# Winograd up-projection: operand scratch moved into the residual tiles, and the first products of five column blocks issued between and after the last second-norm column steps

A Trainium2 kernel in Tile, reviewed for correctness before it was run.

## The reference

~~~python
import math
import jax, jax.numpy as jnp
from jax import lax
import numpy as np
D_MODEL = 1024
BATCH = 1
SEQ = 1024
DEPTH = 1
D_MIX = D_MODEL
D_SSM = D_MIX // 2
SSM_GROUP = 16
N_SSM_GROUPS = D_SSM // SSM_GROUP
SSM_STATE = 64
N_DIR = 2
D_FOURIER = D_MIX - D_SSM
N_FOURIER_HEADS = 4
FOURIER_HEAD_DIM = D_FOURIER // N_FOURIER_HEADS
D_FF = 2816
CONV_WIDTH = 3
RMS_EPS = 1e-6
DT_MIN = 1e-3
DT_MAX = 1e-1
kernel_name = "hymba_style_s5_fnet_convffn_encoder"
def rmsnorm(x, g):
    xf = x.astype(jnp.float32)
    y = xf * lax.rsqrt(jnp.mean(xf * xf, axis=-1, keepdims=True) + RMS_EPS)
    return (y * g.astype(jnp.float32)).astype(x.dtype)
def _ssm_combine(left, right):
    a_l, b_l = left
    a_r, b_r = right
    return a_r * a_l, a_r * b_l + b_r
def s5_direction(uf, lam_re, lam_im, log_dt, b_re, b_im, c_re, c_im, reverse):
    f32 = jnp.float32
    lam = lax.complex(lam_re.astype(f32), lam_im.astype(f32))
    dt = jnp.exp(log_dt.astype(f32))[:, None]
    lam_bar = jnp.exp(lam * dt)
    b = lax.complex(b_re.astype(f32), b_im.astype(f32))
    b_bar = ((lam_bar - 1.0) / lam)[..., None] * b
    c = lax.complex(c_re.astype(f32), c_im.astype(f32))
    bu = jnp.einsum('gph,blgh->blgp', b_bar, uf)
    a = jnp.broadcast_to(lam_bar, (1, uf.shape[1]) + lam_bar.shape)
    _, states = lax.associative_scan(_ssm_combine, (a, bu), reverse=reverse, axis=1)
    return jnp.einsum('ghp,blgp->blgh', c, states).real
def s5_mixer(u, lam_re, lam_im, log_dt, b_re, b_im, c_re, c_im, d_skip, w_glu, b_glu):
    bsz, L, _ = u.shape
    uf = u.astype(jnp.float32)
    ug = uf.reshape(bsz, L, N_SSM_GROUPS, SSM_GROUP)
    y = (s5_direction(ug, lam_re[0], lam_im[0], log_dt[0], b_re[0], b_im[0], c_re[0], c_im[0], False)
         + s5_direction(ug, lam_re[1], lam_im[1], log_dt[1], b_re[1], b_im[1], c_re[1], c_im[1], True))
    y = (y.reshape(bsz, L, D_SSM) + d_skip.astype(jnp.float32) * uf).astype(u.dtype)
    z = jax.nn.gelu(y)
    return z * jax.nn.sigmoid(z @ w_glu + b_glu)
def fourier_mixer(v, w_fourier):
    bsz, L, _ = v.shape
    vh = v.astype(jnp.float32).reshape(bsz, L, N_FOURIER_HEADS, FOURIER_HEAD_DIM)
    mixed = jnp.fft.fft2(vh, axes=(1, 3), norm='ortho').real.astype(v.dtype)
    out = jnp.einsum('blhc,hcd->blhd', mixed, w_fourier)
    return out.reshape(bsz, L, D_FOURIER)
def conv_ffn(h, w_up, conv_w, conv_b, w_down):
    L = h.shape[1]
    up = h @ w_up
    half = CONV_WIDTH // 2
    padded = jnp.pad(up, ((0, 0), (half, half), (0, 0)))
    conv = conv_b
    for k in range(CONV_WIDTH):
        conv = conv + conv_w[k] * padded[:, k:k + L]
    gate, val = jnp.split(conv, 2, axis=-1)
    return (jax.nn.gelu(gate) * val) @ w_down
def setup_inputs(seed: int = 0) -> dict:
    key = jax.random.key(seed)
    ks = jax.random.split(key, 24)
    f32 = jnp.float32
    G, P, H = N_SSM_GROUPS, SSM_STATE, SSM_GROUP
    def nrm(k, shape, scale):
        return jax.random.normal(k, shape, f32) * scale
    x = jax.random.normal(ks[0], (BATCH, SEQ, D_MODEL), f32)
    g_mix = 1.0 + nrm(ks[1], (DEPTH, D_MODEL), 0.02)
    w_in = nrm(ks[2], (DEPTH, D_MODEL, D_MIX), D_MODEL ** -0.5)
    ssm_lam_re = -0.5 * jnp.exp(nrm(ks[3], (DEPTH, N_DIR, G, P), 0.05))
    n_idx = jnp.arange(P, dtype=f32)
    ssm_lam_im = math.pi * n_idx + nrm(ks[4], (DEPTH, N_DIR, G, P), 0.01)
    ssm_log_dt = jax.random.uniform(ks[5], (DEPTH, N_DIR, G), f32,
                                    math.log(DT_MIN), math.log(DT_MAX))
    b_scale = (2.0 * H) ** -0.5
    ssm_b_re = nrm(ks[6], (DEPTH, N_DIR, G, P, H), b_scale)
    ssm_b_im = nrm(ks[7], (DEPTH, N_DIR, G, P, H), b_scale)
    c_scale = P ** -0.5
    ssm_c_re = nrm(ks[8], (DEPTH, N_DIR, G, H, P), c_scale)
    ssm_c_im = nrm(ks[9], (DEPTH, N_DIR, G, H, P), c_scale)
    ssm_d = nrm(ks[10], (DEPTH, D_SSM), 1.0)
    w_glu = nrm(ks[11], (DEPTH, D_SSM, D_SSM), D_SSM ** -0.5)
    b_glu = nrm(ks[12], (DEPTH, D_SSM), 0.02)
    w_fourier = nrm(ks[13], (DEPTH, N_FOURIER_HEADS, FOURIER_HEAD_DIM, FOURIER_HEAD_DIM),
                    FOURIER_HEAD_DIM ** -0.5)
    w_out = nrm(ks[14], (DEPTH, D_MIX, D_MODEL), D_MIX ** -0.5)
    g_ffn = 1.0 + nrm(ks[15], (DEPTH, D_MODEL), 0.02)
    w_up = nrm(ks[16], (DEPTH, D_MODEL, 2 * D_FF), D_MODEL ** -0.5)
    conv_w = nrm(ks[17], (DEPTH, CONV_WIDTH, 2 * D_FF), CONV_WIDTH ** -0.5)
    conv_b = nrm(ks[18], (DEPTH, 2 * D_FF), 0.02)
    w_down = nrm(ks[19], (DEPTH, D_FF, D_MODEL), D_FF ** -0.5)
    g_final = 1.0 + nrm(ks[20], (D_MODEL,), 0.02)
    return {
        "x": x, "g_mix": g_mix, "w_in": w_in,
        "ssm_lam_re": ssm_lam_re, "ssm_lam_im": ssm_lam_im, "ssm_log_dt": ssm_log_dt,
        "ssm_b_re": ssm_b_re, "ssm_b_im": ssm_b_im, "ssm_c_re": ssm_c_re, "ssm_c_im": ssm_c_im,
        "ssm_d": ssm_d, "w_glu": w_glu, "b_glu": b_glu, "w_fourier": w_fourier,
        "w_out": w_out, "g_ffn": g_ffn, "w_up": w_up, "conv_w": conv_w, "conv_b": conv_b,
        "w_down": w_down, "g_final": g_final,
    }
def reference(x, g_mix, w_in, ssm_lam_re, ssm_lam_im, ssm_log_dt, ssm_b_re, ssm_b_im,
              ssm_c_re, ssm_c_im, ssm_d, w_glu, b_glu, w_fourier, w_out, g_ffn, w_up,
              conv_w, conv_b, w_down, g_final):
    h = x
    for i in range(DEPTH):
        xn = rmsnorm(h, g_mix[i])
        proj = xn @ w_in[i]
        u = proj[..., :D_SSM]
        v = proj[..., D_SSM:]
        y_ssm = s5_mixer(u, ssm_lam_re[i], ssm_lam_im[i], ssm_log_dt[i], ssm_b_re[i],
                         ssm_b_im[i], ssm_c_re[i], ssm_c_im[i], ssm_d[i], w_glu[i], b_glu[i])
        y_fft = fourier_mixer(v, w_fourier[i])
        h = h + jnp.concatenate([y_ssm, y_fft], axis=-1) @ w_out[i]
        h = h + conv_ffn(rmsnorm(h, g_ffn[i]), w_up[i], conv_w[i], conv_b[i], w_down[i])
    return rmsnorm(h, g_final)
_drawn_inputs = setup_inputs
def setup_inputs(seed=0):
    import zlib
    import numpy as np
    out = dict(_drawn_inputs(seed))
    spreads = {}
    factors = {'g_mix': 4.707,
     'ssm_lam_re': 8.0,
     'b_glu': 8.0,
     'g_ffn': 4.033,
     'conv_b': 4.046,
     'g_final': 2.95}
    for name, (base, spread) in spreads.items():
        noise = np.random.default_rng([zlib.crc32(name.encode()), seed]).standard_normal(out[name].shape)
        drawn = base * np.exp(spread * noise) if base else spread * noise
        out[name] = __import__('jax').numpy.asarray(drawn.astype(out[name].dtype))
    for name, factor in factors.items():
        out[name] = (out[name] * factor).astype(out[name].dtype)
    return out
~~~

## The kernel before

This version passed the check below.

Parts that the change does not touch are left out, as marked.

~~~python
import math
from contextlib import ExitStack
import numpy as np
import concourse.bass as bass
import concourse.tile as tile
from concourse import mybir
from concourse.masks import make_identity
from concourse._compat import with_exitstack
F32 = mybir.dt.float32
F32R = mybir.dt.float32r
I32 = mybir.dt.int32
BF16 = mybir.dt.bfloat16
AF = mybir.ActivationFunctionType
ALU = mybir.AluOpType
PSUM = bass.MemoryType.PSUM
DRAM = bass.MemoryType.DRAM
P = 128
L = 1024
D = 1024
NS = 8
NCH = 128
D_FF = 2816
NFF = D_FF // P
G = 32
EPS = 1e-6
MAGIC = 12582912.0
LA = 4
NBM = 3
NTM = 2
NWP = 5
NSPLIT = 9
NTAB = 1026
NT4 = 9
MODE = "x"
ON = {
    "V":
        "cb01 cb11 cb23 cb32 cb33 pa00 pa01 pa10 pa100 pa101 pa11 pa110 pa120 pa121 pa130 pa131 pa140 pa141 pa151 pa20 "
        "pa21 pa30 pa40 pa41 pa51 pa60 pa61 pa70 pa71 pa81 pa91 pb00 pb110 pb121 pb130 pb140 pb141 pb150 pb151 pb20 "
        "pb30 pb41 pb50 pb60 pb70 pb71 pb80 pb90 ph4 ra10 ra101 ra11 ra130 ra140 ra150 ra21 ra31 ra40 ra41 ra51 ra60 "
        "ra61 ra71 ra81 ta10 ta11 ta140 ta150 ta20 ta21 ta31 ta80 tc00 tc110 tc120 tc130 tc131 tc50 tc61 tc81 td100 "
        "td11 td111 td131 td141 td151 td21 td30 td40 td50 td60 td61 td70 td80 td90 tw00 tw10 tw11 tw150 tw40 tw51 tw70 "
        "tw71 tw81 vv10 vv20 win00 win31 win40 win70 wo100 wo102 wo103 wo110 wo113 xa11 xa110 xa111 xa120 xa130 xa140 "
        "xa150 xa151 xa50 xa51 xa61 xa70 xa71 xa80 xa91 xm00 xm01 xm10 xm101 xm11 xm111 xm121 xm141 xm20 xm21 xm30 xm31 "
        "xm40 xm41 xm50 xm51 xm60 xm61 xm71 xm81 yl01 yl30 zl00 zl10 zl11 zl20 zl21 zl31 ",
    "G":
        "cb03 cb12 cb13 cb22 cb31 pa150 pa50 pa80 pa90 pb01 pb10 pb111 pb120 pb31 pb40 pb81 pb91 ph2 ra00 ra01 ra100 "
        "ra110 ra111 ra120 ra151 ra20 ra50 ra70 ta01 ta100 ta101 ta110 ta111 ta120 ta121 ta131 ta141 ta151 ta30 ta40 "
        "ta41 ta50 ta51 ta60 ta61 ta70 ta71 ta81 ta91 tc10 tc101 tc11 tc111 tc121 tc140 tc141 tc150 tc20 tc30 tc40 tc41 "
        "tc60 tc70 tc71 tc80 tc91 td00 td01 td10 td101 td110 td120 td121 td130 td140 td150 td20 td41 td51 td91 tw01 "
        "tw100 tw101 tw110 tw111 tw120 tw121 tw130 tw131 tw140 tw141 tw151 tw20 tw21 tw30 tw31 tw60 tw61 tw80 tw91 vv00 "
        "vv01 vv21 win10 win11 win20 win41 win51 win60 win71 wo101 xa00 xa01 xa10 xa100 xa101 xa121 xa131 xa141 xa20 "
        "xa30 xa31 xa41 xa60 xa81 xa90 xm100 xm110 xm120 xm130 xm131 xm140 xm150 xm151 xm70 xm91 yl00 yl10 yl11 yl20 "
        "yl31 zl01 zl30 ",
    "AV":
        "ns2 ",
    "FG":
        "ns5 ",
}
OPT = {key: eng for eng, keys in ON.items() for key in keys.split()}
SEQ = (
    "LG N:0 LX:1 LX:2 LX:3 LW:0 LX:4 LX:5 PR LX:6 N:1 N:2 PO N:3 LX:7 LW:1 N:4 IF N:5 N:6 PH PT:4 U:0:0 PW N:7 PT:2 "
    "GS RC CR GO ME RB P:0 U:1:0 OM:3 U:0:1 P:2 OM:1 LU:0 I:0 OM:0 T:0 U:1:1 P:1 P:3 I:1 P:4 I:2 T:1 U:3 S:0 O:0 "
    "T:3 S:1 U:2 T:2 LU:1 OM:2 T:4 P:5 I:3 T:5 I:4 S:2 O:1 P:6 S:3 OM:5 OM:4 I:5 T:6 VI:2 OM:6 S:4 T:7 O:2 O:3 VI:0 "
    "P:7 VI:3 P:8 FA:0 S:5 I:6 VI:1 O:4 P:9 S:6 LU:2 I:7 OM:7 P:10 O:5 S:7 T:8 F FB:0 FC:0 I:8 I:9 P:11 T:9 O:6 "
    "FA:1 FB:1 FC:1 S:8 OM:9 FA:2 LU:3 T:10 FB:2 O:7 OM:8 FA:3 HL:1 HL:0 T:11 HL:7 FC:2 P:12 T:12 FB:3 I:10 O:8 "
    "HL:4 OM:10 T:13 I:12 S:9 HL:6 I:11 FC:3 P:13 S:11 O:9 P:14 HL:2 WL:0 S:10 OM:11 OM:15 WB:0:1 WL:1 I:14 P:15 "
    "HL:3 T:14 I:13 OM:12 HL:5 T:15 O:10 S:12 S:13 I:15 O:11 OM:13 S:14 WB:0:5 S:15 WB:1:5 WB:0:0 ZS:2 ZS:1 WB:0:4 "
    "O:12 OM:14 O:13 O:14 WB:0:7 O:15 WB:1:4 WB:0:6 ZS:0 ZS:3 WB:0:3 WB:0:2 WB:1:3 WB:1:7 WB:1:2 WB:1:0 WB:1:1 "
    "WB:1:6 "
)
def bc(ap, axis, n):
# ... lines 72 to 76 left out
def encoder_block(
    ctx: ExitStack,
    tc: tile.TileContext,
    x, g_mix, w_in, lam_re, lam_im, log_dt, b_re, b_im, c_re, c_im,
    d_skip, w_glu, b_glu, w_four, w_out, g_ffn, w_up, conv_w, conv_b,
    w_down, g_final, hdft, dtab, alt, dmask, out,
    dbg=None,
):
    nc = tc.nc
    V, A, PE, GP = nc.vector, nc.scalar, nc.tensor, nc.gpsimd
    ps = ctx.enter_context(tc.tile_pool(name="ps", bufs=4, space=PSUM))
    dram = ctx.enter_context(tc.tile_pool(name="dram", bufs=1, space=DRAM))
    const = ctx.enter_context(tc.tile_pool(name="const", bufs=1))
    outer = ctx.enter_context(tc.tile_pool(name="outer", bufs=1))
    big_ = tc.tile_pool(name="big", bufs=1, side="right")
    big = big_.__enter__()
    def opt(key, default):
        v = OPT.get(key, default)
        return {"V": V, "G": GP}.get(v, v) if isinstance(v, str) else v
    chain = {}
    last_mm = [None]
    def bank(name):
        return ps.tile([P, 512], F32, name=name, tag="bank_a")
    def bank2(name):
        return ps.tile([P, 512], F32, name=name, tag="bank_b")
    def after(ins, prev):
        tc.add_manual_dep(
# ... lines 104 to 115 left out
    def t4(name, dt=F32, shape=(P, 1024)):
        return outer.tile(list(shape), dt, name=name, tag="t4", bufs=NT4)
    ident = const.tile([P, P], F32, name="ident")
    make_identity(nc, ident)
    def gbc(src, t, prev=None):
# ... lines 121 to 123 left out
        return t
    def split(dst_hi, dst_lo, src, eng=V):
        A.activation(dst_hi, src, AF.Copy)
        return eng.tensor_sub(dst_lo, src, dst_hi.bitcast(F32))
    st_chain = []
    def st_load(i):
        if st_chain:
            after(i, st_chain[-1])
        st_chain.append(i)
    def load_split(src, a, name, w=None, eng=V, g=None, geng=None):
        st = outer.tile([P, 512], F32, name=name + "_st", tag="st", bufs=5)
        sv = st.rearrange("p (a b) -> p a b", a=a) if a > 1 else st
        st_load(nc.sync.dma_start(sv, src))
        if g is not None:
            if geng == "A":
# ... lines 139 to 142 left out
        if w is None:
            w = outer.tile([P, 2, 512], F32R, name=name, tag="wp", bufs=NWP)
        split(w[:, 0], w[:, 1], st, eng)
        return w.rearrange("p t (a b) -> p t a b", a=a) if a > 1 else w
    def load_cols(src, c0, name, eng=(V, V), g=None, geng=(None, None)):
        v = src[:, c0:c0 + P].rearrange("(k p) c -> p k c", p=P)
        return [load_split(v[:, 4 * i:4 * i + 4], 4, f"{name}_{i}", eng=eng[i],
                           g=None if g is None else g[:, 4 * i:4 * i + 4], geng=geng[i]) for i in range(2)]
    def rstd_of(ss, name, parts=0):
        v = const.tile([P, 1], F32, name=name + "_v", tag="rs_v", bufs=2)
# ... lines 153 to 155 left out
        y = const.tile([P, 1], F32, name=name + "_y", tag="rs_y", bufs=2)
        t = const.tile([P, 1], F32, name=name + "_t", tag="rs_t", bufs=2)
# ... lines 158 to 162 left out
    def normed(src, gb, name, alloc):
        ss = const.tile([P, 1], F32, name=name + "_ss", tag="ss", bufs=2)
# ... lines 165 to 174 left out
    def transposed(xs, s, xh, xl, name, dg=None):
        for hf in range(2):
            pt = bank2(f"{name}_pt{hf}")
            for k in range(4):
                xk = xs[:, (4 * hf + k) * P:(4 * hf + k + 1) * P]
                if dg is None:
                    PE.transpose(pt[:, k * P:(k + 1) * P], xk, ident)
                else:
                    PE.matmul(pt[:, k * P:(k + 1) * P], xk, dg, start=True, stop=True)
            pv = pt.rearrange("p (k t) -> p k t", k=4)
            oh = xh[:, 4 * hf:4 * hf + 4, s * P:(s + 1) * P]
            ol = xl[:, 4 * hf:4 * hf + 4, s * P:(s + 1) * P]
            A.activation(oh, pv, AF.Copy)
            last = V.tensor_sub(ol, pv, oh.bitcast(F32))
        return last
    def proj(w, xh, xl, name, ns=(0, 1), pp=None, c0=0, c1=512, banks=bank):
        if pp is None:
            pp = {n: banks(f"{name}_{n}") for n in ns}
        for k in range(8):
            for wi, xx in ((0, xh), (0, xl), (1, xh)):
                for n in ns:
                    mm(pp[n][:, c0:c1], w[k // 4][:, wi, k % 4], xx[:, k, n * 512 + c0:n * 512 + c1],
                       start=(k == 0 and wi == 0 and xx is xh), stop=(k == 7 and wi == 1))
        return pp
    xv = x[0].rearrange("(c s) d -> s c d", s=NS)
    ov = out.rearrange("o (c s) d -> (o s) c d", s=NS)
    s5 = tc.tile_pool(name="s5", bufs=1)
    sp = s5.__enter__()
    def q(name, shape=(P, G), dt=F32, tag="q", bufs=13):
        return sp.tile(list(shape), dt, name=name, tag=tag, bufs=bufs)
    def keep(name, shape=(P, G), dt=F32):
        return sp.tile(list(shape), dt, name=name)
    NG = 2
    NB = G // NG
    W = 130
    xh = big.tile([P, 8, L], F32R, name="xh", tag="x32", bufs=2)
    xl = big.tile([P, 8, L], F32R, name="xl", tag="x32", bufs=2)
    xrs = [t4(f"xr{s}") for s in range(NS)]
    nc.sync.dma_start(xrs[0], xv[0])
    gm = t4("gm") if MODE == "x" else None
    prow = outer.tile([G, 512], F32, name="prow", tag="st", bufs=5).rearrange("g (a n) -> g a n", a=4)
    if MODE == "w":
# ... lines 217 to 221 left out
    def norm1(s):
        xr = xrs[s]
        ss = const.tile([P, 1], F32, name=f"n1_{s}_ss", tag="ss", bufs=2)
# ... lines 225 to 257 left out
    def params():
        V.tensor_copy(prow[:, 2].rearrange("g (d p) -> g d p", d=2), bc(ldt, 2, 64))
        pp = bank2("pp")
        if MODE == "w":
            PE.transpose(pp[:, 3 * G:3 * G + 8], prow[0:8, 3], ident[:8, :8])
# ... lines 263 to 288 left out
    def place(dst, src, fwd):
        for i in range(2):
            for half, r in ((slice(0, 64), fwd), (slice(64, 128), not fwd)):
                A.activation(part(dst, i)[half], grp(src[i][half, ::-1] if r else src[i][half]), AF.Copy)
    def exp_acc(z, name):
        zc = q(name + "_zc")
# ... lines 295 to 458 left out
    cw = const.tile([P, 188], F32, name="cw")
    rawb = keep("rawb", (P, NB, 2, NG, 16))
    rawc = keep("rawc", (P, NB, 2, NG, 16))
    def raw_b():
        for i, src in enumerate((b_re, b_im)):
            rt = outer.tile([P, 512], F32, name=f"rawb{i}_st", tag="st", bufs=5)
# ... lines 465 to 468 left out
    def raw_c():
        for i, src in enumerate((c_re, c_im)):
            rt = outer.tile([P, 512], F32, name=f"rawc{i}_st", tag="st", bufs=5)
# ... lines 472 to 479 left out
    def rows():
        crow = outer.tile([48, 4, P], F32, name="crow", tag="st", bufs=5)
# ... lines 482 to 484 left out
        brow = outer.tile([4, 512], F32, name="brow", tag="st", bufs=5)[:, 0:P]
# ... lines 486 to 495 left out
    udr = dram.tile([512, NS, NCH], F32, name="udr")
# ... lines 497 to 524 left out
    def load_u(ct):
        u = sp.tile([P, 8, NCH], F32, name=f"u{ct}", tag="u", bufs=2)
# ... lines 527 to 531 left out
        cts[ct].u = u
    def t2(name):
        return q(name, (P, 2 * NG * P), tag="t2", bufs=2)
    def prep_ct(ct):
        for dst, i in ((cbr, 0), (cbi, 1)):
# ... lines 537 to 547 left out
    def prep(b):
# ... lines 549 to 552 left out
        for i, op in ((0, ALU.subtract), (1, ALU.add)):
            m = t2(f"b{b}_{i}").rearrange("p (n s h) -> p n s h", n=2 * NG, s=8)
            opt(f"pb{b}{i}", V).tensor_mul(m, slots(gst, b, i), heads(rawb, b))
            opt(f"pa{b}{i}", V).tensor_tensor(bt[:, i], m[:, 0:NG], m[:, NG:2 * NG], op)
        c.bm = q(f"bm{b}", (P, 2, NG, P), tag="bm", bufs=NBM)
        pt = bank2(f"pbm{b}")
        btv = bt.rearrange("p i g s h -> p (i g) (s h)")
        for n in range(2 * NG):
            PE.transpose(pt[:, n * P:(n + 1) * P], btv[:, n], ident)
        A.activation(c.bm.rearrange("p i g n -> p (i g n)"), pt, AF.Copy)
        pk = bank2(f"pk{b}")
        for g in range(NG):
            for i, cc in ((0, cbr), (1, cbi)):
# ... lines 566 to 572 left out
    def toeplitz(ct):
# ... lines 574 to 582 left out
        kd = dram.tile([240, P], F32, name=f"kd{ct}")
# ... lines 584 to 589 left out
    def tables(b):
        c = bs[b]
        c.wt = q(f"wt{b}", (P, 2, NG, 8, 16), tag="wt", bufs=2)
        for i, op in ((0, ALU.subtract), (1, ALU.add)):
            m = q(f"w{b}_{i}", (P, 2 * NG, 4, 16), tag="t3", bufs=1)
            opt(f"tw{b}{i}", GP).tensor_mul(m, bc(w1t[:, b].rearrange("p i g n -> p (i g) n"), 2, 4),
                                            bc(w2t[:, b, i:i + 2].rearrange("p i g n -> p (i g) n"), 3, 16))
# ... lines 597 to 599 left out
    def out_matrix(b):
        c = bs[b]
        c.cm = q(f"cm{b}", (P, 2, NG, 8, 16), tag="cm", bufs=3)
        for i in range(2):
            m = q(f"c{b}_{i}", (P, 2 * NG, 8, 16), tag="t3", bufs=1)
            opt(f"tc{b}{i}", GP).tensor_mul(m, slots(pst, b, i), heads(rawc, b))
            if i == 0:
# ... lines 607 to 609 left out
    def inputs(b):
        c, ct, sb = bs[b], b // 4, b % 4
        c.ps = pst_ = bank2(f"ps{b}")
        for i in range(2):
            for g in range(NG):
                n = i * NG + g
                c.s_last = PE.matmul(pst_[:, n * P:(n + 1) * P], c.bm[:, i, g], cts[ct].u[:, NG * sb + g],
                                     start=True, stop=True)
    def states(b):
        c = bs[b]
# ... lines 620 to 623 left out
        for i in range(2):
            m = t2(f"r{b}_{i}").rearrange("p (i g c) -> p i g c", i=2, g=NG)
            V.tensor_mul(m, sv, wv if i == 0 else wv[:, ::-1])
            if i == 0:
# ... lines 628 to 641 left out
        for i, op in ((0, ALU.subtract), (1, ALU.add)):
            m = t2(f"x{b}_{i}").rearrange("p (i g c) -> p i g c", i=2, g=NG)
            opt(f"xm{b}{i}", V).tensor_mul(m, xs, wv if i == 0 else wv[:, ::-1])
            opt(f"xa{b}{i}", V).tensor_tensor(c.yy[:, i], m[:, 0], m[:, 1], op)
    def outputs(b):
# ... lines 647 to 649 left out
        ys = cts[ct].ys
        py = bank2(f"py{b}")
        for g in range(NG):
            o = py[:, g * P:(g + 1) * P]
            m = mm(o, cts[ct].u[:, NG * sb + g], cts[ct].tm[:, :, NG * sb + g], start=True, stop=False, key=f"py{b}")
            for i in range(2):
                mm(o, c.yy[:, i, g], c.cm[:, i, g].rearrange("p t h -> p (t h)"),
# ... lines 657 to 661 left out
    def gelu_out(ct):
        z = t4(f"z{ct}")
        for hf in range(2):
            pt = bank2(f"pyt{ct}_{hf}")
            for t in range(4):
                PE.transpose(pt[:, t * P:(t + 1) * P], cts[ct].ys[:, 4 * hf + t].rearrange("p g h -> p (g h)"), ident)
            A.activation(z[:, hf * 512:(hf + 1) * 512], pt, AF.Gelu_apprx_tanh)
        cts[ct].z = z
    fo = Batch()
    cbs = {}
    four_end = [None]
    a256 = const.tile([P, 4], F32, name="a256")
    def four_tables():
        fo.fw = fw = big.tile([P, 8192], F32R, name="fw", tag="x32", bufs=2)
        fo.yf = big.tile([P, 4, 2, L], F32R, name="yf", tag="x32", bufs=2)
        NT = 2 * 2 * NTAB
# ... lines 678 to 681 left out
        for c in range(9):
            n = min(512, NT - 512 * c)
            ft = outer.tile([P, 512], F32, name=f"ft{c}", tag="st", bufs=5)
            i = nc.sync.dma_start(ft[:, :n], dtab[:, 512 * c:512 * c + n])
            if c == 0:
                after(i, last_mm[0])
            st_load(i)
            A.activation(fw[:, 512 * c:512 * c + n], ft[:, :n], AF.Copy)
        ft = outer.tile([P, 512], F32, name="ft9", tag="st", bufs=5)
        st_load(nc.sync.dma_start(ft[0:1, :258], alt))
        A.activation(altr, ft[0:1, :258], AF.Copy)
        hd = t4("hd", shape=(P, 2, 128))
        nc.sync.dma_start(hd, hdft)
        wf = t4("wf", shape=(P, 4, 128))
        nc.sync.dma_start(wf, w_four[0].rearrange("h c d -> c h d"))
        m12 = t4("m12", shape=(P, 2, 4, 128))
        for i in range(2):
            pm = bank(f"pm{i}")
            PE.matmul(pm, hd[:, i], wf.rearrange("p h d -> p (h d)"), start=True, stop=True)
            A.activation(m12[:, i].rearrange("p h d -> p (h d)"), pm, AF.Copy)
        fo.tab, fo.pq, fo.p256, fo.altr, fo.m12 = tab, pq, p256, altr, m12
    def four_fold(h):
        v = vts[h].rearrange("p (s c) -> p s c", s=NS)
        vv = t4(f"vv{h}", shape=(P, 2, 8, 64))
        ve, vo = vv[:, 0], vv[:, 1]
        for o, op in ((ve, ALU.add), (vo, ALU.subtract)):
            eng = opt(f"vv{h}{0 if o is ve else 1}", V if o is ve else GP)
            eng.tensor_tensor(o[:, 1:8], v[:, 1:8, 0:64], v[:, 7:0:-1, 127:63:-1], op)
            eng.tensor_tensor(o[:, 0, 1:64], v[:, 0, 1:64], v[:, 0, 127:64:-1], op)
        cb = t4(f"cb{h}", shape=(P, 4, 8, 32))
        for qq, (o, op) in enumerate(((ve, ALU.add), (ve, ALU.subtract), (vo, ALU.subtract), (vo, ALU.add))):
            eng = opt(f"cb{h}{qq}", V if qq % 2 else GP)
            eng.tensor_tensor(cb[:, qq, 1:8], o[:, 1:8, 0:32], o[:, 7:0:-1, 63:31:-1], op)
# ... lines 715 to 721 left out
    def four_rows(h):
        m12, pq, p256 = fo.m12, fo.pq, fo.p256
        cb = cbs[h]
        for half in range(2):
            pb = bank(f"pq{h}_{half}")
            pbv = pb.rearrange("p (q a d) -> p q a d", q=2, a=2)
            for q2 in range(2):
                for a in range(2):
                    PE.matmul(
                        pbv[:, q2, a],
                        cb[:, 2 * half + q2, 4 * a:4 * a + 4].rearrange("p s c -> p (s c)"),
                        m12[:, half, h], start=True, stop=True)
            split(pq[:, 0, 2 * half:2 * half + 2], pq[:, 1, 2 * half:2 * half + 2], pbv)
        pr = bank(f"p256_{h}")
        PE.matmul(pr[0:1, 0:128], a256[:, h:h + 1], m12[:, 0, h], start=True, stop=True)
        split(p256[:, 0, h], p256[:, 1, h], pr[0:1, 0:128])
    def four_cols(h):
        tab, pq, p256, altr, yf = fo.tab, fo.pq, fo.p256, fo.altr, fo.yf
        y = t4(f"yfs{h}", shape=(P, NS, NCH))
        for par in range(2):
            col = (0, 514)[par]
            ne = (258, 256)[par]
            pe_ = bank(f"pe{h}_{par}")
            po_ = bank(f"po{h}_{par}")
            qe, qo = (0, 2) if par == 0 else (1, 3)
            for dst, qq, c0, n in ((po_, qo, col + ne, 256), (pe_, qe, col, ne)):
                first = True
                for a in range(2):
                    for pi, ti in ((0, 0), (0, 1), (1, 0)):
                        last = a == 1 and pi == 1 and not (par == 0 and dst is pe_)
                        mm(dst[:, :n], pq[:, pi, qq, a], tab[:, ti, a, c0:c0 + n], start=first, stop=last)
                        first = False
                if par == 0 and dst is pe_:
                    mm(dst[:, :n], p256[:, 0, h], altr, start=False, stop=False)
                    mm(dst[:, :n], p256[:, 1, h], altr, start=False, stop=True)
            yl = y[:, par::2, 0:64]
            A.activation(yl, po_[:, :256].rearrange("p (s c) -> p s c", s=4), AF.Copy)
# ... lines 759 to 767 left out
        for i in range(2):
            sl = slice(i * 512, (i + 1) * 512)
            four_end[0] = split(yf[:, h, 0, sl], yf[:, h, 1, sl], yv[:, sl], opt(f"yl{h}{i}", GP))
    def zsplit(ct):
        if not hasattr(fo, "zf"):
            fo.zf = big.tile([P, 4, 2, L], F32R, name="zf", tag="x32", bufs=2)
        for i in range(2):
            sl = slice(i * 512, (i + 1) * 512)
            r = split(fo.zf[:, ct, 0, sl], fo.zf[:, ct, 1, sl], cts[ct].z[:, sl], opt(f"zl{ct}{i}", GP if ct < 3 else V))
        prv["s5_end"] = r
    hs_, h_dma = [None] * NS, [None] * NS
    def load_h(s):
        hs_[s] = t4(f"h{s}")
        h_dma[s] = nc.sync.dma_start(hs_[s], xv[s])
        after(h_dma[s], four_end[0])
    def w_out_block(part, n, k, dst=None):
        r0 = part * 512 + k * P
        return load_split(w_out[0][r0:r0 + P, n * 512:(n + 1) * 512], 1, f"wo{part}_{n}_{k}", dst,
                          opt(f"wo{part}{n}{k}", V))
    def w_out_rows(yk, wo, s, n):
        po = bank(f"pwo_{n}_{s}")
        first = True
        for k in range(4):
            for yi, wi in ((0, 0), (0, 1), (1, 0)):
                i = mm(po, yk(k, yi, s), wo[k][:, wi], start=first,
                       stop=(k == 3 and yi == 1))
                if first:
                    after(i, h_dma[s])
                first = False
        hv = hs_[s][:, n * 512:(n + 1) * 512]
        V.tensor_add(hv, hv, po)
    def yf_k(k, i, s):
# ... lines 800 to 812 left out
    }
    for tok in SEQ.split():
        name, *arg = tok.split(":")
        acts[name](*[int(v) for v in arg])
    s5_end = prv["s5_end"]
    zf = fo.zf
    s5.__exit__(None, None, None)
    x16_ = tc.tile_pool(name="x16", bufs=1)
    x16 = x16_.__enter__()
    def raw(name):
        return x16.tile([P, 512], F32, name=name, tag="ra", bufs=3)
    fp_ = tc.tile_pool(name="fp", bufs=1)
    fp = fp_.__enter__()
    def wd_tile(name):
        return fp.tile([P, 2, 512], F32R, name=name, tag="wd", bufs=3)
    def cv_tile(name):
        return fp.tile([P, L], F32, name=name, tag="cv", bufs=2)
    gf = gbc(g_ffn[0], t4("gf"), s5_end)
    wg = [load_split(w_glu[0][k * P:(k + 1) * P], 1, f"wg{k}") for k in range(4)]
    T2 = x16.tile([P, 2, 4, 512], F32R, name="t2o")
    yss = [x16.tile([P, 4, 2, 512], F32R, name="ys0", tag="t4o"),
           fp.tile([P, 4, 2, 512], F32R, name="ys1")]
    for n in range(2):
        ns_ = slice(n * 512, (n + 1) * 512)
        for m in range(4):
            pg = bank(f"pg{m}_{n}")
            first = True
            for k in range(4):
                for wi, zi in ((0, 0), (0, 1), (1, 0)):
                    mm(pg, wg[k][:, wi, m * P:(m + 1) * P], zf[:, k, zi, ns_],
                       start=first, stop=(k == 3 and wi == 1))
                    first = False
            sg = cv_tile(f"sg{m}_{n}")
            sgm, zs = sg[:, 0:512], sg[:, 512:1024]
            A.activation(sgm, pg, AF.Sigmoid, bias=cw[:, 176 + m:177 + m])
            V.tensor_add(zs, zf[:, m, 0, ns_].bitcast(F32), zf[:, m, 1, ns_].bitcast(F32))
            V.tensor_mul(sgm, sgm, zs)
            split(yss[n][:, m, 0], yss[n][:, m, 1], sgm)
    def ys_k(k, i, s):
        return yss[s // 4][:, k, i, (s % 4) * P:(s % 4 + 1) * P]
    wo = [[w_out_block(0, n, k, wd_tile(f"wot{n}_{k}") if n and k else None) for k in range(4)] for n in range(2)]
    xa = big.tile([P, 2, 2, 4, 512], F32R, name="xa", tag="x32", bufs=2)
    xb = big.tile([P, 2, 2, 4, 512], F32R, name="xb", tag="x32", bufs=2)
    B11, B21, B22, T3 = xa[:, 0], xa[:, 1], xb[:, 0], xb[:, 1]
    T4 = x16.tile([P, 2, 4, 512], F32R, name="t4o", tag="t4o")
    T1 = x16.tile([P, 2, 4, 512], F32R, name="t1o")
    hdr = dram.tile([NS, P, L], F32, name="hdr")
    def raw4(name):
        t = t4(name).rearrange("p (i k t) -> p i k t", i=2, k=4)
        return t[:, 0], t[:, 1]
    def columns(s):
        xs = cv_tile(f"n2_{s}_xs")
        ss = const.tile([P, 2], F32, name=f"n2_{s}_ss", tag="ss2", bufs=2)
        for n in range(2):
            w_out_rows(ys_k, wo[n], s, n)
            sl = slice(n * 512, (n + 1) * 512)
            A.activation(xs[:, sl], hs_[s][:, sl], AF.Square, accum_out=ss[:, n:n + 1])
        r = rstd_of(ss, f"n2_{s}", 2)
        nc.sync.dma_start(hdr[s], hs_[s])
        pv = []
        for hf in range(2):
            sl = slice(hf * 512, (hf + 1) * 512)
            V.scalar_tensor_tensor(xs[:, sl], hs_[s][:, sl], r, gf[:, sl], ALU.mult, ALU.mult)
            pt = bank2(f"n2_{s}_pt{hf}")
            for k in range(4):
                PE.transpose(pt[:, k * P:(k + 1) * P], xs[:, (4 * hf + k) * P:(4 * hf + k + 1) * P], ident)
            pv.append(pt.rearrange("p (k t) -> p k t", k=4))
        c = slice((s % 4) * P, (s % 4 + 1) * P)
        def put(dst, src, eng=V):
            return split(dst[:, 0, :, c], dst[:, 1, :, c], src, eng)
        if s < 4:
            put(B11, pv[0])
            put(B21, pv[1])
            return None
        t1, t3 = raw4(f"t13_{s}")
        t2, t4_ = raw4(f"t24_{s}")
        V.tensor_sub(t1, pv[0], B11[:, 0, :, c].bitcast(F32))
        V.tensor_sub(t1, t1, B11[:, 1, :, c].bitcast(F32))
        V.tensor_sub(t2, pv[1], t1)
        put(T2, t2)
        A.activation(t3, pv[0], AF.Copy)
        V.tensor_sub(t3, pv[1], t3)
        put(T3, t3)
        put(T1, t1, GP)
        GP.tensor_sub(t4_, B21[:, 0, :, c].bitcast(F32), t2)
        GP.tensor_add(t4_, t4_, B21[:, 1, :, c].bitcast(F32))
        put(B22, pv[1])
        return put(T4, t4_, GP)
    for s in range(NS):
        n2_end = columns(s)
    fp_.__exit__(None, None, None)
    pa_ = tc.tile_pool(name="pa", bufs=1, reuse_waits="tile")
    pa = pa_.__enter__()
    adr = [dram.tile([P, L], F32, name=f"adr{j}") for j in range(NFF)]
    def half(name):
        return pa.tile([P, 512], F32, name=name, tag="hf", bufs=6)
    def weights(j):
        blk = []
        for i, c0 in enumerate((j * P, D_FF + j * P)):
            v = w_up[0][:, c0:c0 + P].rearrange("(k p) c -> p k c", p=P)
            for kh in range(2):
                t = outer.tile([P, 512], F32, name=f"wu{j}_{i}{kh}", tag="st", bufs=5)
                st_load(nc.sync.dma_start(t.rearrange("p (k c) -> p k c", k=4), v[:, 4 * kh:4 * kh + 4]))
                blk.append(t)
        A11, A12, A21, A22 = blk
        S1, S2, S4 = (raw(f"ws{j}_{i}") for i in (1, 2, 4))
        GP.tensor_add(S1, A21, A22)
        GP.tensor_sub(S2, S1, A11)
        GP.tensor_sub(A21, A11, A21)
        GP.tensor_sub(S4, A12, S2)
        ops = []
        for i, (t, e) in enumerate(((A11, V), (S2, V), (A12, V), (A21, V), (S1, V), (A22, V), (S4, V))):
            w = outer.tile([P, 2, 512], F32R, name=f"wo{j}_{i}", tag="wp", bufs=NWP)
            split(w[:, 0], w[:, 1], t, e)
            ops.append(w.rearrange("p t (k c) -> p t k c", k=4))
        return ops
    def product(dst, w, xx, fresh, more=False):
        for k in range(4):
            for wi, xi in ((0, 0), (0, 1), (1, 0)):
                mm(dst, w[:, wi, k], xx[:, xi, k], start=(fresh and k == 0 and wi == 0 and xi == 0),
                   stop=(k == 3 and wi == 1), skip=more)
    def conv(src, ct, name):
        cv = t4(name)
        w0, w1, w2, b = (cw[:, k * 44 + ct:k * 44 + ct + 1] for k in range(4))
        A.activation(cv, src, AF.Identity, bias=b, scale=w1)
        def tap(lo, hi, at, w):
            V.scalar_tensor_tensor(cv[:, lo:hi], src[:, at:at + hi - lo], w, cv[:, lo:hi], ALU.mult, ALU.add)
        tap(128, 1024, 0, w0)
        tap(1, 128, 896, w0)
        tap(0, 896, 128, w2)
        tap(896, 1023, 1, w2)
        return cv
    def up_pair(j):
        w11, w2, w12, w3, w1, w22, w4 = weights(j)
        b1, b2, b3, b4 = bank(f"u1_{j}"), bank(f"u2_{j}"), bank2(f"u3_{j}"), bank2(f"u4_{j}")
        cg, cv = t4(f"ug{j}"), t4(f"uv{j}")
        p1, u2, p7 = half(f"p1_{j}"), half(f"u2s_{j}"), half(f"p7_{j}")
        product(b1, w11, B11, True, True)
        A.activation(p1, b1, AF.Copy)
        product(b2, w2, T2, True)
        V.tensor_add(u2, p1, b2)
        product(b1, w12, B21, False, True)
        A.activation(cg[:, 0:512], b1, AF.Copy)
        product(b3, w3, T3, True, True)
        A.activation(p7, b3, AF.Copy)
        GP.tensor_add(p7, p7, u2)
        product(b4, w1, T1, True, True)
        V.tensor_add(cv[:, 512:1024], p7, b4)
        product(b3, w22, T4, False, True)
        V.tensor_add(cv[:, 0:512], u2, b3)
        product(b4, w4, B22, False, True)
        V.tensor_add(cg[:, 512:1024], u2, b4)
        g = conv(cg, j, f"cg{j}")
        v = conv(cv, NFF + j, f"cv{j}")
        A.activation(g, g, AF.Gelu_apprx_tanh)
        V.tensor_mul(g, g, v)
        nc.sync.dma_start(adr[j], g)
    for j in range(NFF):
        up_pair(j)
    gl = gbc(g_final, t4("gl"), n2_end)
    pa_.__exit__(None, None, None)
    x16_.__exit__(None, None, None)
    big_.__exit__(None, None, None)
    pb = ctx.enter_context(tc.tile_pool(name="pb", bufs=1, reuse_waits="tile"))
    def ring(name):
        return pb.tile([P, 2, 512], F32R, name=name, tag="wr", bufs=12)
    def load_ring(src, name):
        w = ring(name)
        st = pb.tile([P, 512], F32, name=name + "_st", tag="sb", bufs=8)
        st_load(nc.sync.dma_start(st, src))
        split(w[:, 0], w[:, 1], st)
        return w
    def out_rows(s, banks):
        end = s == NS - 1
        ss2 = pb.tile([P, 4], F32, name=f"n3_{s}_s2", tag="ss2", bufs=2)
        o = pb.tile([P, L], F32, name=f"o{s}", tag="o", bufs=3)
        hv = hbs[s]
        parts = ((0, 512), (512, 768), (768, 1024)) if end else ((0, 512), (512, 1024))
        for ip, (c0, c1) in enumerate(parts):
            n, sl = c0 // 512, slice(c0, c1)
            V.tensor_add(hv[:, sl], hv[:, sl], banks[n][:, c0 - 512 * n:c1 - 512 * n])
            sq = pb.tile([P, 512], F32, name=f"n3_{s}_sq{ip}", tag="sq", bufs=2)
            A.activation(sq[:, 0:c1 - c0], hv[:, sl], AF.Square, accum_out=ss2[:, ip:ip + 1])
            if n == 0 or end:
                GP.tensor_mul(o[:, sl], hv[:, sl], gl[:, sl])
        r = rstd_of(ss2, f"n3_{s}", len(parts))
        if end:
            A.activation(o[:, 0:384], o[:, 0:384], AF.Copy, scale=r)
            nc.sync.dma_start(ov[s][:, 0:384], o[:, 0:384])
            V.tensor_scalar(o[:, 384:1024], o[:, 384:1024], r, None, ALU.mult)
            nc.scalar.dma_start(ov[s][:, 384:1024], o[:, 384:1024])
        else:
            A.activation(o[:, 0:512], o[:, 0:512], AF.Copy, scale=r)
            V.scalar_tensor_tensor(o[:, 512:1024], hv[:, 512:1024], r, gl[:, 512:1024], ALU.mult, ALU.mult)
            nc.sync.dma_start(ov[s], o)
    def down_group(half, js, acc):
        ops = []
        for j in js:
            at = load_ring(adr[j][:, half * 512:half * 512 + 512], f"at{half}_{j}")
            wd = [load_ring(w_down[0][j * P:(j + 1) * P, n * 512:(n + 1) * 512], f"wd{half}_{j}_{n}")
                  for n in range(2)]
            ops.append((j, at, wd))
        for si in range(4):
            for n in range(2):
                for j, at, wd in ops:
                    for ai, wi in ((0, 0), (0, 1), (1, 0)):
                        mm(acc[si][n], at[:, ai, si * P:(si + 1) * P], wd[n][:, wi],
                           start=(j == 0 and ai == 0 and wi == 0), stop=(j == NFF - 1 and ai == 1))
            if js[-1] == NFF - 1:
                out_rows(4 * half + si, acc[si])
    GROUPS = ((0, 1), (2, 3)) + tuple((j,) for j in range(4, 18)) + ((18, 19, 20, 21),)
    hbs = {}
    for half in range(2):
        acc = [[(bank if si < 2 else bank2)(f"pd{half}_{si}_{n}") for n in range(2)] for si in range(4)]
        for js in GROUPS:
            if js[0] in (8, 10, 12, 14):
                s = 4 * half + (js[0] - 8) // 2
                hbs[s] = t4(f"hb{s}")
                st_load(nc.sync.dma_start(hbs[s], hdr[s]))
            down_group(half, js, acc)
_INS = ['x', 'g_mix', 'w_in', 'ssm_lam_re', 'ssm_lam_im', 'ssm_log_dt', 'ssm_b_re', 'ssm_b_im', 'ssm_c_re',
        'ssm_c_im', 'ssm_d', 'w_glu', 'b_glu', 'w_fourier', 'w_out', 'g_ffn', 'w_up', 'conv_w', 'conv_b',
        'w_down', 'g_final']
_OUTS = [((1, 1024, 1024), 'float32')]
# ... lines 1037 to 1040 left out
def _constants():
    i = np.arange(128)
    ang = 2.0 * np.pi * (np.outer(i, i) % 128) / 128.0
    sc = 1.0 / math.sqrt(1024.0 * 128.0)
    hdft = np.stack([np.cos(ang) * sc, np.sin(ang) * sc], axis=1).astype(np.float32)
# ... lines 1046 to 1063 left out
def kernel(**inputs):
# ... lines 1065 to 1072 left out
    for name, a in feeds:
        arrays[f"in_{name}_dram"] = a
        args.append(nc.dram_tensor(f"in_{name}_dram", a.shape, _mybir.dt.from_np(a.dtype), kind="ExternalInput").ap())
    for i, (shape, dtype) in enumerate(_OUTS):
        dt = _mybir.dt.from_np(_np.dtype(dtype))
        args.append(nc.dram_tensor(f"out_{i}_dram", shape, dt, kind="ExternalOutput").ap())
    with _tile.TileContext(nc, schedule_with_timeline_sim=True) as tc:
        encoder_block(tc, *args)
    r = _run(nc, [arrays], core_ids=[0])
    return r.results[0]["out_0_dram"]
~~~

## The change

The change builds the Winograd operands T1 to T4 in place in the residual tiles `hs_[s]`, which are free once their row block has been stored to `hdr` and normalised. That removes the separate `t13`/`t24` scratch. It also splits each up-projection pair, so that the two products needing only B11 and B21 (`first_half`) can be issued for blocks 0 to 4 between and after the last `columns(s)` steps, giving the tensor engine work while T1 to T4 are being formed. The intermediate P1 is parked in the upper half of `cg`, so the `hf` ring shrinks from six to four.

~~~diff
--- before.py
+++ after.py
@@ -31,8 +31,9 @@
 NSPLIT = 9
 NTAB = 1026
 NT4 = 9
 MODE = "x"
+EARLY = {5: (0,), 6: (1, 2), 7: (3, 4)}
 ON = {
     "V":
         "cb01 cb11 cb23 cb32 cb33 pa00 pa01 pa10 pa100 pa101 pa11 pa110 pa120 pa121 pa130 pa131 pa140 pa141 pa151 pa20 "
         "pa21 pa30 pa40 pa41 pa51 pa60 pa61 pa70 pa71 pa81 pa91 pb00 pb110 pb121 pb130 pb140 pb141 pb150 pb151 pb20 "
@@ -856,10 +857,10 @@
     B11, B21, B22, T3 = xa[:, 0], xa[:, 1], xb[:, 0], xb[:, 1]
     T4 = x16.tile([P, 2, 4, 512], F32R, name="t4o", tag="t4o")
     T1 = x16.tile([P, 2, 4, 512], F32R, name="t1o")
     hdr = dram.tile([NS, P, L], F32, name="hdr")
-    def raw4(name):
-        t = t4(name).rearrange("p (i k t) -> p i k t", i=2, k=4)
+    def raw4(s):
+        t = hs_[s].rearrange("p (i k t) -> p i k t", i=2, k=4)
         return t[:, 0], t[:, 1]
     def columns(s):
         xs = cv_tile(f"n2_{s}_xs")
         ss = const.tile([P, 2], F32, name=f"n2_{s}_ss", tag="ss2", bufs=2)
@@ -880,53 +881,48 @@
         c = slice((s % 4) * P, (s % 4 + 1) * P)
         def put(dst, src, eng=V):
             return split(dst[:, 0, :, c], dst[:, 1, :, c], src, eng)
         if s < 4:
+            r11, r21 = raw4(s)
             put(B11, pv[0])
+            A.activation(r11, pv[0], AF.Copy)
             put(B21, pv[1])
+            A.activation(r21, pv[1], AF.Copy)
             return None
-        t1, t3 = raw4(f"t13_{s}")
-        t2, t4_ = raw4(f"t24_{s}")
-        V.tensor_sub(t1, pv[0], B11[:, 0, :, c].bitcast(F32))
-        V.tensor_sub(t1, t1, B11[:, 1, :, c].bitcast(F32))
+        t1, t4_ = raw4(s - 4)
+        t2, t3 = raw4(s)
+        A.activation(t3, pv[0], AF.Copy)
+        V.tensor_sub(t1, pv[0], t1)
         V.tensor_sub(t2, pv[1], t1)
+        V.tensor_sub(t3, pv[1], t3)
+        GP.tensor_sub(t4_, t4_, t2)
+        put(B22, pv[1])
+        put(T1, t1, GP)
         put(T2, t2)
-        A.activation(t3, pv[0], AF.Copy)
-        V.tensor_sub(t3, pv[1], t3)
         put(T3, t3)
-        put(T1, t1, GP)
-        GP.tensor_sub(t4_, B21[:, 0, :, c].bitcast(F32), t2)
-        GP.tensor_add(t4_, t4_, B21[:, 1, :, c].bitcast(F32))
-        put(B22, pv[1])
         return put(T4, t4_, GP)
-    for s in range(NS):
-        n2_end = columns(s)
-    fp_.__exit__(None, None, None)
-    pa_ = tc.tile_pool(name="pa", bufs=1, reuse_waits="tile")
-    pa = pa_.__enter__()
     adr = [dram.tile([P, L], F32, name=f"adr{j}") for j in range(NFF)]
     def half(name):
-        return pa.tile([P, 512], F32, name=name, tag="hf", bufs=6)
-    def weights(j):
-        blk = []
-        for i, c0 in enumerate((j * P, D_FF + j * P)):
-            v = w_up[0][:, c0:c0 + P].rearrange("(k p) c -> p k c", p=P)
-            for kh in range(2):
-                t = outer.tile([P, 512], F32, name=f"wu{j}_{i}{kh}", tag="st", bufs=5)
-                st_load(nc.sync.dma_start(t.rearrange("p (k c) -> p k c", k=4), v[:, 4 * kh:4 * kh + 4]))
-                blk.append(t)
-        A11, A12, A21, A22 = blk
+        return pa.tile([P, 512], F32, name=name, tag="hf", bufs=4)
+    def weight_block(j, i, kh, name):
+        c0 = i * D_FF + j * P
+        t = outer.tile([P, 512], F32, name=name, tag="st", bufs=5)
+        st_load(nc.sync.dma_start(t.rearrange("p (k c) -> p k c", k=4),
+                                  w_up[0][:, c0:c0 + P].rearrange("(k p) c -> p k c", p=P)[:, 4 * kh:4 * kh + 4]))
+        return t
+    def operand(t, name, e=V):
+        w = outer.tile([P, 2, 512], F32R, name=name, tag="wp", bufs=NWP)
+        split(w[:, 0], w[:, 1], t, e)
+        return w.rearrange("p t (k c) -> p t k c", k=4)
+    def weights(j, early):
+        A11, A12, A21, A22 = (weight_block(j, i, kh, f"wu{j}_{i}{kh}") for i in range(2) for kh in range(2))
         S1, S2, S4 = (raw(f"ws{j}_{i}") for i in (1, 2, 4))
         GP.tensor_add(S1, A21, A22)
         GP.tensor_sub(S2, S1, A11)
         GP.tensor_sub(A21, A11, A21)
         GP.tensor_sub(S4, A12, S2)
-        ops = []
-        for i, (t, e) in enumerate(((A11, V), (S2, V), (A12, V), (A21, V), (S1, V), (A22, V), (S4, V))):
-            w = outer.tile([P, 2, 512], F32R, name=f"wo{j}_{i}", tag="wp", bufs=NWP)
-            split(w[:, 0], w[:, 1], t, e)
-            ops.append(w.rearrange("p t (k c) -> p t k c", k=4))
-        return ops
+        return [None if early and i in (0, 2) else operand(t, f"wo{j}_{i}")
+                for i, t in enumerate((A11, S2, A12, A21, S1, A22, S4))]
     def product(dst, w, xx, fresh, more=False):
         for k in range(4):
             for wi, xi in ((0, 0), (0, 1), (1, 0)):
                 mm(dst, w[:, wi, k], xx[:, xi, k], start=(fresh and k == 0 and wi == 0 and xi == 0),
@@ -941,19 +937,31 @@
         tap(1, 128, 896, w0)
         tap(0, 896, 128, w2)
         tap(896, 1023, 1, w2)
         return cv
-    def up_pair(j):
-        w11, w2, w12, w3, w1, w22, w4 = weights(j)
-        b1, b2, b3, b4 = bank(f"u1_{j}"), bank(f"u2_{j}"), bank2(f"u3_{j}"), bank2(f"u4_{j}")
-        cg, cv = t4(f"ug{j}"), t4(f"uv{j}")
-        p1, u2, p7 = half(f"p1_{j}"), half(f"u2s_{j}"), half(f"p7_{j}")
+    done = {}
+    def first_half(j, w11, w12):
+        b1 = bank(f"u1_{j}")
+        cg = t4(f"ug{j}")
         product(b1, w11, B11, True, True)
-        A.activation(p1, b1, AF.Copy)
-        product(b2, w2, T2, True)
-        V.tensor_add(u2, p1, b2)
+        A.activation(cg[:, 512:1024], b1, AF.Copy)
+        yield cg
         product(b1, w12, B21, False, True)
         A.activation(cg[:, 0:512], b1, AF.Copy)
+    def early_pair(j):
+        w11, w12 = (operand(weight_block(j, 0, kh, f"we{j}_{kh}"), f"we{j}_{kh}_o") for kh in range(2))
+        done[j], = first_half(j, w11, w12)
+    def up_pair(j):
+        w11, w2, w12, w3, w1, w22, w4 = weights(j, j in done)
+        b2, b3, b4 = bank(f"u2_{j}"), bank2(f"u3_{j}"), bank2(f"u4_{j}")
+        cv = t4(f"uv{j}")
+        u2, p7 = half(f"u2s_{j}"), half(f"p7_{j}")
+        fh = iter(()) if j in done else first_half(j, w11, w12)
+        cg = done[j] if j in done else next(fh)
+        product(b2, w2, T2, True)
+        V.tensor_add(u2, cg[:, 512:1024], b2)
+        for _ in fh:
+            pass
         product(b3, w3, T3, True, True)
         A.activation(p7, b3, AF.Copy)
         GP.tensor_add(p7, p7, u2)
         product(b4, w1, T1, True, True)
@@ -966,8 +974,15 @@
         v = conv(cv, NFF + j, f"cv{j}")
         A.activation(g, g, AF.Gelu_apprx_tanh)
         V.tensor_mul(g, g, v)
         nc.sync.dma_start(adr[j], g)
+    for s in range(NS):
+        n2_end = columns(s)
+        for j in EARLY.get(s, ()):
+            early_pair(j)
+    fp_.__exit__(None, None, None)
+    pa_ = tc.tile_pool(name="pa", bufs=1, reuse_waits="tile")
+    pa = pa_.__enter__()
     for j in range(NFF):
         up_pair(j)
     gl = gbc(g_final, t4("gl"), n2_end)
     pa_.__exit__(None, None, None)
~~~

## The check

The check is the build for the chip, then a run in the instruction-level simulator with its race detector on. The run must end, and the outputs must be finite and agree with the reference within bounds. The ways it can end:

A. it passes
B. a data race: two accesses to the same memory (SBUF, PSUM or DRAM) that nothing orders, a PSUM bank conflict among them
C. a semaphore race: a wait that different increments can meet, or an increment or clear that is not ordered with a wait and can change what the wait sees
D. deadlock or hang: instructions wait on each other for ever, whether the build finds the cycle, the simulator stops, or the run times out
E. NaN or inf turns up in an output or on the way
F. wrong values: finite, but they differ from the reference by more than the check allows
G. a read of memory that was never written or still holds another tile's data, or an access out of bounds
H. the build refuses the kernel: no space, an operand or instruction that the hardware rules do not allow, or a check of the builder such as low-precision accumulation
I. the chip stops the program with an error

## The review, before the run

**In-place operands.** `raw4(s)` now views `hs_[s]`. Its earlier readers are the in-place `V.tensor_add(hv, hv, po)`, the store `nc.sync.dma_start(hdr[s], hs_[s])`, the square and the `scalar_tensor_tensor`. All are traced before the new writes, so Tile orders the overwrite. The residual is later reloaded from `hdr` into `hbs`, so nothing needs the old contents.

The algebra holds:
- t1 becomes B12 − B11.
- t2 becomes B22 − T1.
- t3 becomes B22 − B12.
- t4_ becomes B21 − T2.

Slots s−4 and s hold the right halves. B11 and B21 are kept as plain fp32 copies, at least as accurate as hi plus lo. The GpSimd operations touch only SBUF.

**P1 in `cg`.** `cg[:, 512:1024]` takes P1, is read by `V.tensor_add(u2, cg[:, 512:1024], b2)`, and is overwritten only at the end by u2 + b4. The partial read of b1 followed by `product(b1, w12, B21, False, True)` is the same pattern as before. The Trainium skill's PSUM page allows a synchronised read in the middle of a group.

**Python.** `done[j], = first_half(...)` exhausts the generator, so the second product is issued. `next(fh)` followed by `for _ in fh` does the same in `up_pair`. The order A11, A12, A21, A22 is preserved. The `None` operands are never used when `j in done`. `pa` is bound before `half` is called.

**t4 slots (9).** These start as h0..h7 plus gf. After `columns(5)`, h0, h4, h1 and h5 can be released, so ug0 fits. Later steps free more. At `up_pair(0)`, five ug tiles plus uv0, cg0 and cv0 make eight. This is safe.

**st slots (5).** The early loads use two per pair. They may stall behind their splits, but `columns` takes no `st` tile. `hf` now needs two per pair and has four.

**wp slots (5).** This place deserves the least trust. The wo list is built with `wd_tile(f"wot{n}_{k}") if n and k else None`. All four n=0 blocks and the n=1, k=0 block therefore come from `wp`. That is 4 + 1 = 5 tiles, and `NWP = 5`. Every `columns(s)` up to s=7 reads them through `w_out_rows(ys_k, wo[n], s, n)`, so none is released before the matmuls of `columns(7)`.

`early_pair(0)` is traced after `columns(5)` and asks `operand(...)` for two more `wp` tiles. Their first write must wait for `columns(7)`. Reordering would be harmless if the later columns could run ahead, so the next question is whether anything pins them.

**bank_a order (4 banks).** `first_half` takes `b1 = bank(f"u1_{j}")`, and `w_out_rows` takes `bank(f"pwo_{n}_{s}")`, both with tag `bank_a`. In code order the first writes run pwo_1_5, u1_0, pwo_0_6, pwo_1_6, u1_1, u1_2, pwo_0_7. Tiles of one tag are first written in that order.

This closes a cycle:
- pwo_0_6 waits behind u1_0.
- u1_0 needs we0_0_o.
- we0_0_o needs a `wp` slot.
- The first `wp` slot is freed only after pwo_0_7's matmuls.
- pwo_0_7 comes after pwo_0_6 in the same tag.

A free PSUM bank does not help, because the order blocks, not the count. The earlier version asked for up-projection weights only after all eight `columns`, so it had no such cycle. No changed line moves wo out of `wp` or raises `NWP`. Only looser ordering within a tag would let columns 6 and 7 overtake u1_0.

**Races, values, space.** Dependences are tracked by Tile, no pool grows, and `hf` shrinks. No uninitialised read was found.

Chances: A 18%, B 2%, C 1%, D 72%, E 1%, F 2%, G 1%, H 3%, I 0%.

Forecast: D

## The result

The version deadlocked.

~~~text
DeadlockException: Deadlock detected!
Tile we0_0_o_3791 (needed by I-3792, InstActivation from kernel.py::127) is waiting for a slot of tag 'wp' of pool 'outer' (bufs=5); all of that tag's slots are held by wo0_0_0_3328, wo0_0_1_3333, wo0_0_2_3338, wo0_0_3_3343, wo0_1_0_3348.
Tile we2_1_3942 (needed by I-3943, InstDMACopy from kernel.py::909) is waiting for a slot of tag 'st' of pool 'outer' (bufs=5); all of that tag's slots are held by we0_0_3789, we0_1_3794, we1_0_3899, we1_1_3904, we2_0_3937.
If the tiles on a line above must be live at the same time, raise bufs= for their tag or give some of them another tag.
  line 1094, in kernel: with _tile.TileContext(nc, schedule_with_timeline_sim=True) as tc:
~~~

## The repair

A later version passed the same check. Against the failing version:

~~~diff
--- before.py
+++ after.py
@@ -26,19 +26,19 @@
 MAGIC = 12582912.0
 LA = 4
 NBM = 3
 NTM = 2
 NWP = 5
 NSPLIT = 9
 NTAB = 1026
 NT4 = 9
 MODE = "x"
-EARLY = {5: (0,), 6: (1, 2), 7: (3, 4)}
+EARLY = {}
 ON = {
     "V":
         "cb01 cb11 cb23 cb32 cb33 pa00 pa01 pa10 pa100 pa101 pa11 pa110 pa120 pa121 pa130 pa131 pa140 pa141 pa151 pa20 "
         "pa21 pa30 pa40 pa41 pa51 pa60 pa61 pa70 pa71 pa81 pa91 pb00 pb110 pb121 pb130 pb140 pb141 pb150 pb151 pb20 "
         "pb30 pb41 pb50 pb60 pb70 pb71 pb80 pb90 ph4 ra10 ra101 ra11 ra130 ra140 ra150 ra21 ra31 ra40 ra41 ra51 ra60 "
         "ra61 ra71 ra81 ta10 ta11 ta140 ta150 ta20 ta21 ta31 ta80 tc00 tc110 tc120 tc130 tc131 tc50 tc61 tc81 td100 "
         "td11 td111 td131 td141 td151 td21 td30 td40 td50 td60 td61 td70 td80 td90 tw00 tw10 tw11 tw150 tw40 tw51 tw70 "
         "tw71 tw81 vv10 vv20 win00 win31 win40 win70 wo100 wo102 wo103 wo110 wo113 xa11 xa110 xa111 xa120 xa130 xa140 "
         "xa150 xa151 xa50 xa51 xa61 xa70 xa71 xa80 xa91 xm00 xm01 xm10 xm101 xm11 xm111 xm121 xm141 xm20 xm21 xm30 xm31 "
~~~

## Why

**Who holds the slots.** The `wp` tag has `NWP = 5` slots. The line `wo = [[w_out_block(0, n, k, wd_tile(f"wot{n}_{k}") if n and k else None) for k in range(4)] for n in range(2)]` passes `None` for all four n=0 blocks and for n=1, k=0. In `load_split`, `None` means a `wp` tile, so five are taken. The tool names exactly these holders: `wo0_0_0`, `wo0_0_1`, `wo0_0_2`, `wo0_0_3` and `wo0_1_0`. Every `columns(s)` reads them through `w_out_rows(ys_k, wo[n], s, n)`, so none can be released before the matmuls of `columns(7)`.

**Where the waiter stands.** With `EARLY = {5: (0,), 6: (1, 2), 7: (3, 4)}` the code order is `columns(5)`, `early_pair(0)`, `columns(6)`, `early_pair(1)`, `early_pair(2)`, `columns(7)`, then pairs 3 and 4. `early_pair(0)` asks `operand` for `we0_0_o` from the same tag. The holders come first in code order and the waiter second. The holders' last reads, in `columns(7)`, come after the waiter.

**Why columns 6 and 7 cannot overtake.** A late request would be harmless if the remaining columns could run ahead of it. `first_half` takes `b1 = bank(f"u1_{j}")` and `w_out_rows` takes `bank(f"pwo_{n}_{s}")`, and both use tag `bank_a`. Tiles of one tag are first written in code order, so `pwo_0_6` comes after `u1_0`. The first write of `u1_0` is `product(b1, w11, B11, True, True)`, which needs `we0_0_o`. The cycle is then:
- `we0_0_o` needs a `wp` slot.
- The first such slot is freed by the matmuls into `pwo_0_7`.
- `pwo_0_7` follows `pwo_0_6` in the tag.
- `pwo_0_6` follows `u1_0`.
- `u1_0` needs `we0_0_o`.

**The second line of the message.** Loads run ahead of their splits. Five `st` slots fill with `we0_0`, `we0_1`, `we1_0`, `we1_1` and `we2_0`, two each for pairs 0 and 1 and one for pair 2. Each is freed only by its split, and each split writes a `wp` tile: `we0_0_o` itself or one queued behind it. So `we2_1` finds no slot. This is a consequence, since `columns` takes no `st` tile.

**The repair.** One line, `EARLY = {}`, makes `EARLY.get(s, ())` empty. `early_pair` is never called, `done` stays empty, and `weights` builds all seven operands inside `up_pair`. The first up-projection request for `wp` and the first `u1_` bank now both come after `columns(7)`, so holders are released without needing any later request. That breaks the cycle and does not merely quiet the check. The price is the early issue itself, which is switched off. Nothing else differs, so the in-place operands, the `hf` ring of four and P1 parked in `cg` passed as the failing version wrote them. `early_pair` was not run to completion in any version shown.

**Not settled.** The message prints the `wp` and `st` waits but no waiter on `bank_a`; that link rests on the first-write rule. The body of `mm` and its ordering edges are among the lines left out, so a further edge between the matmuls may close the same cycle. Two more `wp` slots might also open it, at 2 × 512 × 4 = 4 KiB per partition each. That is not run, and whether the space exists is not shown.

## On a chip

Nothing reaches the chip, because the build found the cycle while it gave out slots and stopped. The code shows that the wait is real under this allocation and order: the early weights cannot be written until `columns(7)` has read the slot, and `columns(7)` is queued behind them. No run on a chip is shown.

## The review in hindsight

The review was right, and its letter matches. The deciding step was to expand `wd_tile(f"wot{n}_{k}") if n and k else None` into a count: "That is 4 + 1 = 5 tiles, and `NWP = 5`." The tool lists those same five holders.

It then asked whether columns 6 and 7 could run ahead, instead of stopping at a full ring. It wrote out the first-write order of `bank_a`, "pwo_1_5, u1_0, pwo_0_6, pwo_1_6, u1_1, u1_2, pwo_0_7". Without that step the full ring could not have been told from a mere stall.

Its `st` remark, "They may stall behind their splits, but `columns` takes no `st` tile", fits the second line of the message, a jam downstream of `wp`. Its finding that the in-place operands and the smaller `hf` ring were sound agrees with the repaired version, which keeps both and passes. Its slot count for `t4` with early pairs was not tested by the runs shown, since the repair removes those pairs. No real flaw shows.

## What to carry to other kernels

When work is moved earlier, between the steps of a loop, list every tag it draws from and count the tiles that the remaining steps still read. A full ring whose slots only those remaining steps release is a deadlock if they cannot overtake the moved work. Check next whether the two share another tag, such as a PSUM bank tag, whose first-write order puts the moved work in front. When the tool prints several waiters, find the one whose holders are waiting on code that comes later, and test whether the others are just its consequences.
